# A change to a kernel

A Trainium2 kernel in Tile. Each change is traced through the code before it is run; then its result is given, and at the end why.

## The inputs

From the reference program:

~~~python
D_MODEL = 1024
BATCH = 1
SEQ = 1024
DEPTH = 1
MIX_WIDTH = D_MODEL
HEAD_DIM = 64
N_HEADS = (MIX_WIDTH // 2) // HEAD_DIM
N_KV_HEADS = 2
ATTN_WIDTH = N_HEADS * HEAD_DIM
KV_WIDTH = N_KV_HEADS * HEAD_DIM
CONV_CH = MIX_WIDTH - ATTN_WIDTH
CONV_GROUPS = CONV_CH // HEAD_DIM
CONV_W = 31
IN_WIDTH = ATTN_WIDTH + 2 * KV_WIDTH + 2 * CONV_CH
Q_BLOCK = 128
GRID_W = 64
ROPE_THETA = 10000.0
ROPE_AXIS_DIM = HEAD_DIM // 2
N_KEYS = 128
N_EXPERTS = N_KEYS * N_KEYS
PEER_HEADS = 8
PEER_DQ = 256
PEER_TOPK = 16
TOKEN_CHUNK = 128
EPS = 1e-6
kernel_name = "hybrid_conv_gqa_peer_encoder"
_drawn_inputs = setup_inputs
def setup_inputs(seed: int = 0) -> dict:
    key = jax.random.key(seed)
    ks = jax.random.split(key, 16)
    f32 = jnp.float32
    nrm = lambda k, shp, sc: jax.random.normal(k, shp, f32) * sc
    return {
        "x": nrm(ks[0], (BATCH, SEQ, D_MODEL), 1.0),
        "norm1_g": 1.0 + nrm(ks[1], (D_MODEL,), 0.02),
        "w_in": nrm(ks[2], (D_MODEL, IN_WIDTH), D_MODEL ** -0.5),
        "q_norm_g": 1.0 + nrm(ks[3], (HEAD_DIM,), 0.02),
        "k_norm_g": 1.0 + nrm(ks[4], (HEAD_DIM,), 0.02),
        "conv_dw": nrm(ks[5], (CONV_W, 1, CONV_CH), CONV_W ** -0.5),
        "conv_b": nrm(ks[6], (CONV_CH,), 0.01),
        "conv_ln_g": 1.0 + nrm(ks[7], (CONV_CH,), 0.02),
        "conv_ln_b": nrm(ks[8], (CONV_CH,), 0.01),
        "w_out": nrm(ks[9], (MIX_WIDTH, D_MODEL), MIX_WIDTH ** -0.5),
        "norm2_g": 1.0 + nrm(ks[10], (D_MODEL,), 0.02),
        "peer_wq": nrm(ks[11], (D_MODEL, PEER_HEADS * PEER_DQ), D_MODEL ** -0.5),
        "peer_keys": nrm(ks[12], (2, N_KEYS, PEER_DQ // 2), (PEER_DQ // 2) ** -0.5),
        "peer_u": nrm(ks[13], (N_EXPERTS, D_MODEL), D_MODEL ** -0.5),
        "peer_v": nrm(ks[14], (N_EXPERTS, D_MODEL), 0.3),
        "final_g": 1.0 + nrm(ks[15], (D_MODEL,), 0.02),
    }
def setup_inputs(seed=0):
    import zlib
    import numpy as np
    out = dict(_drawn_inputs(seed))
    spreads = {}
    factors = {'norm1_g': 3.265,
     'q_norm_g': 8.0,
     'k_norm_g': 8.0,
     'conv_b': 14.269,
     'conv_ln_g': 11.79,
     'conv_ln_b': 23.676,
     'norm2_g': 9.994,
     'final_g': 8.215}
    for name, (base, spread) in spreads.items():
        noise = np.random.default_rng([zlib.crc32(name.encode()), seed]).standard_normal(out[name].shape)
        drawn = base * np.exp(spread * noise) if base else spread * noise
        out[name] = __import__('jax').numpy.asarray(drawn.astype(out[name].dtype))
    for name, factor in factors.items():
        out[name] = (out[name] * factor).astype(out[name].dtype)
    return out
~~~

## The kernel

This version passes the check below. Parts that the changes do not touch are left out, as marked.

~~~python
from contextlib import ExitStack
import numpy as np
import concourse.bass as bass
import concourse.tile as tile
from concourse import mybir
import concourse._compat as _compat
def _warn_once_fixed(msg, *args, **kwargs):
    kwargs.pop("level", None)
_compat.warn_once_per_call_stack = _warn_once_fixed
_compat.log.warn_once_per_call_stack = _warn_once_fixed
try:
    import concourse.bass as _b
    _b.log.warn_once_per_call_stack = _warn_once_fixed
except Exception:
    pass
F32 = mybir.dt.float32
F32R = mybir.dt.float32r
BF = mybir.dt.bfloat16
I32 = mybir.dt.int32
U32 = mybir.dt.uint32
AF = mybir.ActivationFunctionType
ALU = mybir.AluOpType
AX = mybir.AxisListType
PSUM = bass.MemoryType.PSUM
RIGHT = "right"
DRAM = bass.MemoryType.DRAM
P = 128
D = 1024
T = 1024
NT = T // P
DC = D // P
NH = 8
HD = 64
CW = 31
PAD = (CW - 1) // 2
NCT = 4
PH = 8
NK = 128
KK = 16
EPS = 1e-6
NEG = -3.4028234663852886e38
NB = [KK // (a + 1) for a in range(KK)]
NCAND = sum(NB)
NG = 3
TB = 32
GCH = 4
NPERS = 4
K0 = 40
WIN = 2
NVI = 5
KW = 3.5
KB = 1.6
MAN = True
NROW = 5
# ... lines 55 to 60 stand in the diff
    V, A, G, PE, SY = nc.vector, nc.scalar, nc.gpsimd, nc.tensor, nc.sync
    def f(ap):
        return ap.bitcast(F32)
    def bc(ap, n, axis):
        s = list(ap.shape)
        return ap.unsqueeze(axis).to_broadcast(s[:axis] + [n] + s[axis:])
    def row(name):
        a = I[name]
        return bass.AP(tensor=a.tensor, offset=a.offset, ap=[[0, P], [1, a.shape[-1]]])
    def chain(*gens):
        for g_ in gens:
            yield from g_
    const = ctx.enter_context(tc.tile_pool(name="const", bufs=1))
    small = ctx.enter_context(tc.tile_pool(name="small", bufs=4))
    dram = ctx.enter_context(tc.tile_pool(name="dram", bufs=1, space=DRAM))
    ident = const.tile([P, P], F32, name="ident")
    SY.dma_start(ident[:], I["ident"])
    ones = const.tile([P, P], F32, name="ones")
    V.memset(ones[:], 1.0)
    mhalf = const.tile([P, 16], F32, name="mhalf")
    V.memset(mhalf[:], -0.5)
    def rpow(dst, src, n, scale):
        m = small.tile([P, 16], F32, name="rp")
        G.tensor_scalar(m[:, :n], src, scale, EPS, op0=ALU.mult, op1=ALU.add)
        G.tensor_tensor(dst, m[:, :n], mhalf[:, :n], op=ALU.pow)
    def rms_scale(src, junk):
        ss = small.tile([P, 1], F32, name="ss")
        A.activation(junk, src, AF.Square, accum_out=ss[:])
        rs = small.tile([P, 1], F32, name="rs")
        rpow(rs[:], ss[:], 1, 1.0 / D)
        return rs
    def split(hi, lo, src, hi_eng=A, lo_eng=V):
        if hi_eng is A:
            A.copy(hi, src)
        else:
            hi_eng.tensor_copy(hi, src)
        lo_eng.tensor_tensor(lo, src, f(hi), op=ALU.subtract)
    def mm3(ps, ah, al, bh, bl, start, stop):
        PE.matmul(ps, ah, bh, start=start, stop=False)
        PE.matmul(ps, ah, bl, start=False, stop=False)
        PE.matmul(ps, al, bh, start=False, stop=stop)
    with ExitStack() as fr:
        qk = fr.enter_context(tc.tile_pool(name="qk", bufs=1))
        Q = qk.tile([P, NT, NH * HD], F32, name="Q")
        KP = qk.tile([P, 2, T], F32R, name="KP")
        VV = qk.tile([P, NT, 2 * HD], F32, name="VV")
        cw = qk.tile([P, NCT, CW], F32, name="cw")
        cvec = qk.tile([P, 3, NCT], F32, name="cvec")
        y = [qk.tile([P, T], F32, name=f"y{c}") for c in range(NCT)]
# ... lines 110 to 215 stand in the diff
                a = I[nm]
                SY.dma_start(gq[:, 2 * j, :], row(nm))
# ... lines 218 to 288 stand in the diff
            SY.dma_start(dbg["VV"], VV[:])
            for c in range(NCT):
# ... lines 291 to 418 stand in the diff
                if h == NH - 1:
                    rz = small.tile([P, NH], F32, name="rz")
                    V.reciprocal(rz[:], sums_[t][:])
                    mo = b_.tile([P, NH, HD], F32, name="mo", tag="mo", bufs=2)
                    V.tensor_tensor(mo[:], po[:].rearrange("p (h d) -> p h d", d=HD), bc(rz[:], HD, 2), op=ALU.mult)
# ... lines 424 to 442 stand in the diff
    if dbg is not None and "x2" in dbg:
        SY.dma_start(dbg["x2"].rearrange("(t p) d -> p t d", p=P), X[:])
    if dbg is not None and dbg.get("stop") == "front":
        for t in range(NT):
            SY.dma_start(out[t * P:(t + 1) * P, :], X[:, t, :])
        ctx.close()
        return
    ND = NT - NG
    TD = ND * P
    SD = dram.tile([NT, P, 2 * PH, NK], F32, name="SD")
    GD = dram.tile([max(TD // TB, 1), P, NK, TB], F32, name="GD")
    HDm = dram.tile([K0, P, TD], F32, name="HDm")
    HND = dram.tile([max(NG, 1), P, D], F32, name="HND")
    gp = ctx.enter_context(tc.tile_pool(name="gp", bufs=1))
    h_ = ExitStack()
    hp_ = h_.enter_context(tc.tile_pool(name="hnp", bufs=1))
    HN = [hp_.tile([P, DC, TD], F32R, name=f"HN{p}") for p in range(2)]
    u_ = ExitStack()
    tk = u_.enter_context(tc.tile_pool(name="tk", bufs=1))
    up = u_.enter_context(tc.tile_pool(name="up", bufs=1))
    psu = u_.enter_context(tc.tile_pool(name="psU", bufs=1, space=PSUM))
    ge, gg = {}, {}
    iota = tk.tile([P, NK], F32, name="iota")
    SY.dma_start(iota[:], I["iota"])
    keys = up.tile([P, 2, NK], F32, name="keys")
    SY.dma_start(keys[:], I["keysT"])
    HG = [up.tile([P, DC, NG * P], F32R, name=f"HG{p}") for p in range(2)] if NG else None
    def hnorm(t, wp, g2):
        h = wp.tile([P, D], F32, name="hn", tag="hn", bufs=2)
        rs = rms_scale(X[:, t, :], h[:])
        V.scalar_tensor_tensor(h[:], X[:, t, :], rs[:], g2[:], op0=ALU.mult, op1=ALU.mult)
        if t < NG:
            A.dma_start(HND[t], h[:])
        if dbg is not None and "hn" in dbg:
            SY.dma_start(dbg["hn"][t * P:(t + 1) * P, :], h[:])
        dst, o = (HG, t * P) if t < NG else (HN, (t - NG) * P)
        for q4 in range(2):
            pt = psu.tile([P, 4, P], F32, name="ptH", tag="g", bufs=2)
            for j in range(4):
                PE.transpose(pt[:, j, :], h[:, (q4 * 4 + j) * P:(q4 * 4 + j + 1) * P], ident[:])
            split(dst[0][:, q4 * 4:q4 * 4 + 4, o:o + P], dst[1][:, q4 * 4:q4 * 4 + 4, o:o + P], pt[:])
    with tc.tile_pool(name="wp", bufs=1) as wp:
        g2 = wp.tile([P, D], F32, name="g2")
        SY.dma_start(g2[:], row("norm2_g"))
        for t in (*range(NG, NT), *range(NG)):
            hnorm(t, wp, g2)
    gb = u_.enter_context(tc.tile_pool(name="gb", bufs=1))
    cuts = [(a, b) for a, b in (((0, 3), (3, ND - 3)) if ND in (5, 6) else [(a, min(4, ND - a)) for a in range(0, ND, 4)])]
    groups = [(HN, a, NG + a, b) for a, b in cuts] + ([(HG, 0, 0, NG)] if NG else [])
    blocks = [(g, blk) for g in groups for blk in range(2 * PH)]
    wst = {}
    def wload(b):
        if b < len(blocks):
            raw = up.tile([P, DC, P], F32, name="wqr", tag="raw", bufs=2)
            SY.dma_start(raw[:], I["peer_wq"][blocks[b][1]])
            wst["raw", b] = raw
    def wsplit(b):
        if b < len(blocks):
            hi = up.tile([P, DC, P], F32R, name="wqh", tag="uh", bufs=2)
# ... lines 502 to 504 left out
    def wmat(b):
        (src, o, t0, n), blk = blocks[b]
        N = n * P
        hi, lo = wst.pop(("w", b))
        pq = psu.tile([P, 2, 512], F32, name="pqT", tag="h", bufs=2)
        for dc in range(DC):
# ... lines 511 to 540 left out
    TT, VI, SS = {}, {}, {}
    def sload(t, hd):
        s_ = tk.tile([P, 2, NK], F32, name="s", tag="s", bufs=3)
        SY.dma_start(s_[:], SD[t, :, 2 * hd:2 * hd + 2, :])
        SS[t, hd] = s_
    def topk1(t, hd):
# ... lines 547 to 550 left out
        s_ = SS.pop((t, hd))
        for half in range(2):
            top16(s_[:, half, :], NK, v[:, half, hd, :], ix[:, half, hd, :])
    def topk2(t):
# ... lines 555 to 558 left out
        cs = tk.tile([P, PH, NCAND], F32, name="cs", tag="cs", bufs=1)
        ci = tk.tile([P, PH, NCAND], F32, name="ci", tag="ci", bufs=1)
        for (dst, src) in ((cs, v), (ci, xf)):
# ... lines 562 to 615 left out
        else:
# ... lines 617 to 621 left out
            pt = psu.tile([P, 3, P], F32, name="ptT", tag="s", bufs=2)
# ... lines 623 to 657 left out
    class Gather:
        def __init__(self):
            self.seq = [(ph, t, k) for t in range(NG) for ph in (0, 1) for k in range(P)]
            self.ni = self.nc = 0
            self.rows = {}
            self.hh, self.aa = {}, {}
# ... lines 664 to 670 left out
        def adv(self, n=1):
            for _ in range(n):
                if self.nc >= len(self.seq):
                    return
                while self.ni < len(self.seq) and self.ni < self.nc + NROW:
                    self.issue()
                ph, t, k = self.seq[self.nc]
                r = self.rows.pop(self.nc)
                self.nc += 1
                if ph == 0:
                    if k == 0:
                        self.h = rp.tile([P, D], F32, name="hng", tag="hng", bufs=1)
                        SY.dma_start(self.h[:], HND[t])
                        self.hh[t] = gp.tile([P, P], F32, name=f"hh{t}")
                    jk = rp.tile([P, D], BF, name="gjk", tag="gjk", bufs=1)
                    V.scalar_tensor_tensor(jk[:], r[:], 1.0, self.h[:], op0=ALU.mult, op1=ALU.mult,
                                           accum_out=self.hh[t][:, k:k + 1])
                    if k == P - 1:
                        aa = gp.tile([P, P], F32, name=f"aa{t}")
                        A.activation(aa[:], self.hh[t][:], AF.Gelu_apprx_tanh)
                        V.tensor_tensor(aa[:], aa[:], gg[t][:], op=ALU.mult)
                        self.aa[t] = aa
                else:
                    V.scalar_tensor_tensor(X[:, t, :], r[:], self.aa[t][:, k:k + 1], X[:, t, :], op0=ALU.mult, op1=ALU.add)
# ... lines 695 to 699 left out
    RAW = {}
    def uload(i, pool, bufs):
        raw = pool.tile([P, DC, P], F32, name="ur", tag="raw", bufs=bufs)
        SY.dma_start(raw[:], I["peer_uT"][i])
        RAW["u", i] = raw
    def usplit(i, pool):
        raw = RAW.pop(("u", i))
# ... lines 707 to 712 left out
        for dc in range(d0, d1):
# ... lines 714 to 734 left out
    def kprefetch():
        n1 = sum(1 for k in klist[:ks["i"]] if k[0] == "1")
# ... lines 737 to 788 left out
    with tc.manual_schedule():
# ... lines 790 to 812 left out
        def ustep():
# ... lines 814 to 816 left out
            sg = ust["seg"]
# ... lines 818 to 848 left out
    rp = ctx.enter_context(tc.tile_pool(name="rp", bufs=1, side=RIGHT))
    with ExitStack() as vs:
        vp = vs.enter_context(tc.tile_pool(name="vp", bufs=1))
        psv = vs.enter_context(tc.tile_pool(name="psV", bufs=1, space=PSUM))
# ... lines 853 to 871 left out
        def vload(i):
            raw = vp.tile([P, D], F32, name="vr", tag="raw", bufs=RB)
            SY.dma_start(raw[:], I["peer_v"][i * P:(i + 1) * P, :])
            RAW["v", i] = raw
        def vsplit(i):
            raw = RAW.pop(("v", i))
# ... lines 878 to 907 left out
        def rotate(w, i):
# ... lines 909 to 913 left out
            pr = psv.tile([P, 512], F32, name="prot", tag="r", bufs=2)
# ... lines 915 to 974 left out
def host_arrays(inputs):
# ... lines 976 to 999 left out
    cs = np.cos(ang.astype(np.float64)).astype(np.float32)
    sn = np.sin(ang.astype(np.float64)).astype(np.float32)
    C = np.concatenate([cs, cs], -1).reshape(T, HD)
    S = np.concatenate([-sn, sn], -1).reshape(T, HD)
# ... lines 1004 to 1016 left out
~~~

## The check

Each version is built for the chip and then run in the instruction-level simulator with its race detector on. The run must end, and the outputs must be finite and agree with the reference within bounds. A version can fail by a data race, a semaphore race, a deadlock, NaN or inf, wrong values, a read of memory that it has not written, or a refusal by the build. The simulator fills memory that was never written with NaN and refuses most reads of bytes that still belong to an earlier tile. Tile gives a tile its slot at its first write; tiles of one tag take their slots in the order in which the code first writes them, while other ready work may be reordered; a deadlock over slots is found when the kernel is built.

## Change 1, to the kernel above

~~~diff
--- before.py
+++ after.py
@@ -55,6 +55,10 @@
 PGAT = 0
 RB = 4
 NACT = 0
+RH = 4
+CP1 = 4
+CP2 = 3
+CV2 = 2
 def peer_block(tc, I, out, dbg=None):
     nc = tc.nc
     ctx = ExitStack()
@@ -110,106 +114,193 @@
         cv = fr.enter_context(tc.tile_pool(name="cv", bufs=4))
         cm_ = fr.enter_context(tc.tile_pool(name="cm", bufs=1))
         hp = [None] * NCT
-        def conv_tile(c):
-            if c < 3:
-                V.tensor_scalar(y[c][:], hp[c][:, 0:T], cw[:, c, 0:1], cvec[:, 0, c:c + 1], op0=ALU.mult, op1=ALU.add)
+        def taps_v(c):
+            V.tensor_scalar(y[c][:], hp[c][:, 0:T], cw[:, c, 0:1], cvec[:, 0, c:c + 1], op0=ALU.mult, op1=ALU.add)
+            yield
+            for w in range(1, CW):
+                V.scalar_tensor_tensor(y[c][:], hp[c][:, w:w + T], cw[:, c, w:w + 1], y[c][:],
+                                       op0=ALU.mult, op1=ALU.add)
                 yield
-                for w in range(1, CW):
-                    V.scalar_tensor_tensor(y[c][:], hp[c][:, w:w + T], cw[:, c, w:w + 1], y[c][:],
-                                           op0=ALU.mult, op1=ALU.add)
+        def taps_p(c):
+            A.activation(y[c][:], hp[c][:, 0:T], AF.Identity, bias=cvec[:, 0, c:c + 1], scale=cw[:, c, 0:1])
+            yield
+            for w in range(1, CW):
+                for o in (0, 512):
+                    m = cm_.tile([P, 512], F32, name="cm", tag="cm", bufs=2)
+                    A.activation(m[:], hp[c][:, w + o:w + o + 512], AF.Copy, scale=cw[:, c, w:w + 1])
+                    G.tensor_tensor(y[c][:, o:o + 512], y[c][:, o:o + 512], m[:], op=ALU.add)
                     yield
-            else:
-                A.activation(y[c][:], hp[c][:, 0:T], AF.Identity, bias=cvec[:, 0, c:c + 1], scale=cw[:, c, 0:1])
-                for w in range(1, CW):
-                    for o in (0, 512):
-                        m = cm_.tile([P, 512], F32, name="cm", tag="cm", bufs=2)
-                        A.activation(m[:], hp[c][:, w + o:w + o + 512], AF.Copy, scale=cw[:, c, w:w + 1])
-                        G.tensor_tensor(y[c][:, o:o + 512], y[c][:, o:o + 512], m[:], op=ALU.add)
-                    yield
-        sides = []
-        class Side:
-            def __init__(self, gen):
-                self.gen, self.done = gen, False
+        class Steps:
+            def __init__(self):
+                self.q = []
+            def add(self, gen):
+                self.q.append(gen)
             def adv(self, n):
-                for _ in range(n):
-                    if not self.done and next(self.gen, "end") == "end":
-                        self.done = True
+                while n > 0 and self.q:
+                    if next(self.q[0], "end") == "end":
+                        self.q.pop(0)
+                    else:
+                        n -= 1
+        ct_v, ct_p = Steps(), Steps()
         with ExitStack() as st:
             a_ = st.enter_context(tc.tile_pool(name="A", bufs=1))
             ps = st.enter_context(tc.tile_pool(name="psA", bufs=2, space=PSUM))
-            g1 = a_.tile([P, D], F32, name="g1")
+            st.enter_context(tc.manual_schedule())
+            g1 = a_.tile([P, D], F32, name="g1", tag="wqkv", bufs=8)
             gq = a_.tile([P, 4, HD], F32, name="gq")
-            HT = [[a_.tile([P, 2, 512], F32R, name=f"HT{p}_{i}", tag="hT", bufs=16) for i in range(8)] for p in range(2)]
+            HT = [[a_.tile([P, 4, 512], F32R, name=f"HT{p}_{i}") for i in range(4)] for p in range(2)]
+            raws = {}
             def hT(p, dc, t0, n):
                 th, o = divmod(t0, 512)
-                return HT[p][th * 4 + dc // 2][:, dc % 2, o:o + n]
-            def prep(t):
-                h = a_.tile([P, D], F32, name="h", tag="h", bufs=2)
-                SY.dma_start(h[:], I["x"][t * P:(t + 1) * P, :])
-                if t == 0:
-                    SY.dma_start(g1[:], row("norm1_g"))
-                jk = a_.tile([P, D], BF, name="jk", tag="jk", bufs=1)
+                return HT[p][th * 2 + dc // 4][:, dc % 4, o:o + n]
+            def load(key):
+                r = a_.tile([P, D], F32, name="h", tag="h", bufs=RH)
+                if key[0] == "x":
+                    SY.dma_start(r[:], I["x"][key[1] * P:(key[1] + 1) * P, :])
+                elif key[0] == "ag":
+                    SY.dma_start(r[:].rearrange("p (c n) -> p c n", c=DC), I["w_ag"][key[1]])
+                else:
+                    SY.dma_start(r[:, :768], I["w_qkv"][:, key[1], :])
+                raws[key] = r
+            order = [("x", 0), ("x", 1), ("ag", 7), ("x", 2), ("ag", 3), ("x", 3), ("x", 4), ("x", 5), ("x", 6), ("x", 7)]
+            order += [("ag", b) for c in (0, 1, 2) for b in (NCT + c, c)]
+            order += [("q", j) for j in range(DC)]
+            ol = dict(i=0)
+            def more(n=1):
+                for _ in range(n):
+                    if ol["i"] < len(order):
+                        load(order[ol["i"]])
+                        ol["i"] += 1
+            def prep_a(t):
+                h = raws[("x", t)]
+                jk = a_.tile([P, D], BF, name="jk", tag="jk", bufs=2)
                 rs = rms_scale(h[:], jk[:])
                 V.scalar_tensor_tensor(h[:], h[:], rs[:], g1[:], op0=ALU.mult, op1=ALU.mult)
+            def prep_b(t):
+                h = raws.pop(("x", t))
+                th, o = divmod(t * P, 512)
                 for q4 in range(2):
-                    pt = ps.tile([P, 4, P], F32, name="ptA", tag="t")
+                    pt = ps.tile([P, 4, P], F32, name="ptA", tag="t", bufs=4)
                     for j in range(4):
                         dc = q4 * 4 + j
                         PE.transpose(pt[:, j, :], h[:, dc * P:(dc + 1) * P], ident[:])
-                    for j in range(2):
-                        dc = q4 * 4 + 2 * j
-                        th, o = divmod(t * P, 512)
-                        split(HT[0][th * 4 + dc // 2][:, :, o:o + P], HT[1][th * 4 + dc // 2][:, :, o:o + P],
-                              pt[:, 2 * j:2 * j + 2, :])
-            PQ = {}
-            def qkv(t):
-                pq = ps.tile([P, 768], F32, name="pq", tag="big")
+                    split(HT[0][th * 2 + q4][:, :, o:o + P], HT[1][th * 2 + q4][:, :, o:o + P], pt[:])
+                more()
+            WAG, WQ, PA = {}, {}, {}
+            def wsplit_ag(b, lo_eng=V):
+                raw = raws.pop(("ag", b))
+                hl = [a_.tile([P, DC, P], F32R, name="wag", tag="wqkv", bufs=8) for _ in range(2)]
+                split(hl[0][:], hl[1][:], raw[:].rearrange("p (c n) -> p c n", c=DC), lo_eng=lo_eng)
+                WAG[b] = hl
+                more()
+            def wsplit_q(j, lo_eng):
+                if j % 2 == 0:
+                    WQ[j // 2] = [a_.tile([P, 2, 768], F32R, name=f"wq{p}{j}", tag="wqkv", bufs=8) for p in range(2)]
+                hl = WQ[j // 2]
+                raw = raws.pop(("q", j))
+                split(hl[0][:, j % 2, :], hl[1][:, j % 2, :], raw[:, :768], lo_eng=lo_eng)
+                more()
+            def ag_mm(c, th, k):
+                if k == 1:
+                    PA[c, th] = ps.tile([P, 2, 512], F32, name="pa", tag="big", bufs=2)
+                w = WAG[k * NCT + c]
                 for dc in range(DC):
-                    for st3 in range(3):
-                        for (n0, n1) in ((0, 512), (512, 768)):
-                            PE.matmul(pq[:, n0:n1], hT((0, 0, 1)[st3], dc, t * P, P),
-                                      WQ[(0, 1, 0)[st3]][dc // 2][:, dc % 2, n0:n1],
-                                      start=dc == 0 and st3 == 0, stop=dc == DC - 1 and st3 == 2)
-                PQ[t] = pq
-            KR = {}
-            def rope_(t):
-                pq = PQ.pop(t)
-                rope = a_.tile([P, 4, HD], F32, name="rope", tag="rope", bufs=2)
-                SY.dma_start(rope[:, 0:2, :], I["rope"][t])
+                    mm3(PA[c, th][:, k, :], w[0][:, dc, :], w[1][:, dc, :],
+                        hT(0, dc, th * 512, 512), hT(1, dc, th * 512, 512), dc == 0, dc == DC - 1)
+            def ag_sg(c, th):
+                sg = a_.tile([P, 512], F32, name="sg", tag="jk", bufs=2)
+                A.activation(sg[:], PA[c, th][:, 1, :], AF.Sigmoid)
+                PA[c, th] = (PA[c, th], sg)
+            def ag_mul(c, th):
+                pa, sg = PA.pop((c, th))
+                if th == 0:
+                    hp[c] = cv.tile([P, T + 2 * PAD], F32, name=f"hp{c}", tag="hp")
+                    V.memset(hp[c][:, :PAD], 0.0)
+                    V.memset(hp[c][:, PAD + T:], 0.0)
+                V.tensor_tensor(hp[c][:, PAD + th * 512:PAD + (th + 1) * 512], pa[:, 0, :], sg[:], op=ALU.mult)
+            PK, PQ, NQ, KR = {}, {}, {}, {}
+            def kv_mm(t, dcs=range(DC)):
+                if dcs[0] == 0:
+                    PK[t] = ps.tile([P, 512], F32, name="pkv", tag="t", bufs=4)
+                for dc in dcs:
+                    for s3 in range(3):
+                        PE.matmul(PK[t][:, :256], hT((0, 0, 1)[s3], dc, t * P, P), WQ[dc // 2][(0, 1, 0)[s3]][:, dc % 2, 512:768],
+                                  start=dc == 0 and s3 == 0, stop=dc == DC - 1 and s3 == 2)
+            def q_mm(t, dcs=range(DC)):
+                if dcs[0] == 0:
+                    PQ[t] = ps.tile([P, 2, 512], F32, name="pq", tag="big", bufs=2)
+                for dc in dcs:
+                    for s3 in range(3):
+                        PE.matmul(PQ[t][:, 0, :], hT((0, 0, 1)[s3], dc, t * P, P), WQ[dc // 2][(0, 1, 0)[s3]][:, dc % 2, 0:512],
+                                  start=dc == 0 and s3 == 0, stop=dc == DC - 1 and s3 == 2)
+            RP = {}
+            def rope_ld(t):
+                r = a_.tile([P, 4, HD], F32, name="rope", tag="rope", bufs=2)
+                SY.dma_start(r[:, 0:2, :], I["rope"][t])
+                RP[t] = r
+            def rope_w(t):
+                r = RP[t]
                 for cs in range(2):
-                    G.tensor_tensor(rope[:, 2 + cs, :], rope[:, cs, :], gq[:, 2 + cs, :], op=ALU.mult)
-                    G.tensor_tensor(rope[:, cs, :], rope[:, cs, :], gq[:, cs, :], op=ALU.mult)
-                sq = a_.tile([P, 640], F32, name="sq", tag="nq", bufs=2)
-                A.activation(sq[:], pq[:, :640], AF.Square)
+                    G.tensor_tensor(r[:, 2 + cs, :], r[:, cs, :], gq[:, 2 + cs, :], op=ALU.mult)
+                for cs in range(2):
+                    G.tensor_tensor(r[:, cs, :], r[:, cs, :], gq[:, cs, :], op=ALU.mult)
+            def norm1(t, src, nh, tag):
+                sq = a_.tile([P, nh * HD], F32, name="sq", tag=tag, bufs=RH if tag == "h" else 3)
+                A.activation(sq[:], src, AF.Square)
                 ss = small.tile([P, 10], F32, name="ss10")
-                V.tensor_reduce(ss[:], sq[:].rearrange("p (h d) -> p h d", d=HD), axis=AX.X, op=ALU.add)
+                V.tensor_reduce(ss[:, :nh], sq[:].rearrange("p (h d) -> p h d", d=HD), axis=AX.X, op=ALU.add)
                 rs10 = small.tile([P, 10], F32, name="rs10")
-                rpow(rs10[:], ss[:], 10, 1.0 / HD)
-                n = a_.tile([P, 10, HD], F32, name="nq", tag="nq", bufs=2)
-                V.tensor_tensor(n[:], pq[:, :640].rearrange("p (h d) -> p h d", d=HD), bc(rs10[:], HD, 2), op=ALU.mult)
-                A.copy(VV[:, t, :], pq[:, 640:768])
-                t2 = a_.tile([P, 10, HD], F32, name="t2", tag="nq", bufs=2)
+                rpow(rs10[:, :nh], ss[:, :nh], nh, 1.0 / HD)
+                NQ[t, nh] = rs10
+            def norm2(t, src, nh, tag, cs, dst):
+                rs10 = NQ.pop((t, nh))
+                rope = RP[t]
+                n = a_.tile([P, nh, HD], F32, name="h", tag=tag, bufs=RH if tag == "h" else 3)
+                V.tensor_tensor(n[:], src.rearrange("p (h d) -> p h d", d=HD), bc(rs10[:, :nh], HD, 2), op=ALU.mult)
+                t2 = a_.tile([P, nh, HD], F32, name="t2", tag=tag, bufs=RH if tag == "h" else 3)
+                for half in range(2):
+                    o = t2[:].rearrange("p h (a b c) -> p h a b c", a=2, b=2)[:, :, :, half, :]
+                    i0 = n[:].rearrange("p h (a b c) -> p h a b c", a=2, b=2)[:, :, :, 1 - half, :]
+                    i1 = rope[:, cs + 1, :].rearrange("p (a b c) -> p a b c", a=2, b=2)[:, :, half, :]
+                    V.tensor_tensor(o, i0, bc(i1, nh, 1), op=ALU.mult)
+                G.tensor_tensor(n[:], n[:], bc(rope[:, cs, :], nh, 1), op=ALU.mult)
+                G.tensor_tensor(dst, n[:], t2[:], op=ALU.add)
+            def k1(t):
+                norm1(t, PK[t][:, 0:128], 2, "nk")
+                A.copy(VV[:, t, :], PK[t][:, 128:256])
+            def k2(t):
                 kr = a_.tile([P, 2, HD], F32, name="kr", tag="kr", bufs=2)
-                for (h0, nh, cs, dst) in ((8, 2, 2, kr[:]), (0, 8, 0, Q[:, t, :].rearrange("p (h d) -> p h d", d=HD))):
-                    nn = n[:, h0:h0 + nh, :]
-                    for half in range(2):
-                        o = t2[:, h0:h0 + nh, :].rearrange("p h (a b c) -> p h a b c", a=2, b=2)[:, :, :, half, :]
-                        i0 = nn.rearrange("p h (a b c) -> p h a b c", a=2, b=2)[:, :, :, 1 - half, :]
-                        i1 = rope[:, cs + 1, :].rearrange("p (a b c) -> p a b c", a=2, b=2)[:, :, half, :]
-                        V.tensor_tensor(o, i0, bc(i1, nh, 1), op=ALU.mult)
-                    G.tensor_tensor(dst, nn, bc(rope[:, cs, :], nh, 1), op=ALU.mult)
-                    G.tensor_tensor(dst, dst, t2[:, h0:h0 + nh, :], op=ALU.add)
+                norm2(t, PK.pop(t)[:, 0:128], 2, "nk", 2, kr[:])
                 KR[t] = kr
-            def ktrans(t):
+            def k3(t):
                 kr = KR.pop(t)
-                pk = ps.tile([P, 4, P], F32, name="pk", tag="t")
                 kd = a_.tile([P, 2, 2, HD], F32, name="kd", tag="kd", bufs=1)
                 V.tensor_copy(kd[:], bc(kr[:], 2, 2))
+                pk = ps.tile([P, 4, P], F32, name="pk", tag="t", bufs=4)
                 for kv in range(2):
                     PE.transpose(pk[:, kv, :], kd[:, kv].rearrange("p a b -> p (a b)"), ident[:])
                 dst = KP[:, :, t * P:(t + 1) * P]
                 A.copy(dst, pk[:, 0:2, :])
                 V.tensor_tensor(dst[HD:], pk[HD:, 0:2, :], f(dst[HD:]), op=ALU.subtract)
+            def q1(t):
+                norm1(t, PQ[t][:, 0, :], 8, "h")
+            def q2(t):
+                norm2(t, PQ.pop(t)[:, 0, :], 8, "h", 0, Q[:, t, :].rearrange("p (h d) -> p h d", d=HD))
+                RP.pop(t)
+            more(2)
+            SY.dma_start(g1[:], row("norm1_g"))
+            more(RH - 2)
+            prep_a(0)
+            prep_a(1)
+            prep_b(0)
+            wsplit_ag(7, G)
+            prep_a(2)
+            prep_b(1)
+            wsplit_ag(3, G)
+            prep_a(3)
+            prep_b(2)
+            prep_a(4)
+            prep_b(3)
             SY.dma_start(cw[:], I["conv_w"])
             SY.dma_start(cvec[:], I["conv_vec"])
             for j, nm in enumerate(["q_norm_g", "k_norm_g"]):
@@ -218,71 +309,102 @@
                 for b4 in range(4):
                     SY.dma_start(gq[:, 2 * j + 1, b4 * 16:b4 * 16 + 16],
                                  bass.AP(tensor=a.tensor, offset=a.offset + (b4 ^ 1) * 16, ap=[[0, P], [1, 16]]))
+            ag_mm(3, 0, 1)
+            prep_a(5)
+            prep_b(4)
+            ag_mm(3, 0, 0)
+            ag_sg(3, 0)
+            prep_a(6)
+            prep_b(5)
+            prep_a(7)
+            prep_b(6)
+            prep_b(7)
+            ag_mul(3, 0)
             V.tensor_scalar(gq[:, 0:2, :], gq[:, 0:2, :], HD ** -0.5, None, op0=ALU.mult)
-            WAG = {}
-            def load_ag(c):
-                w = []
-                for blk in (c, NCT + c):
-                    hl = [a_.tile([P, DC, P], F32R, name="wag", tag="wqkv", bufs=8) for _ in range(2)]
-                    for d0 in range(0, DC, 4):
-                        raw = a_.tile([P, 4, P], F32, name="wr2", tag="wraw", bufs=1)
-                        SY.dma_start(raw[:], I["w_ag"][blk, :, d0:d0 + 4, :])
-                        split(hl[0][:, d0:d0 + 4, :], hl[1][:, d0:d0 + 4, :], raw[:])
-                    w.append(hl)
-                WAG[c] = w
-            def aggate(c):
-                w = WAG.pop(c)
-                hpc = cv.tile([P, T + 2 * PAD], F32, name=f"hp{c}", tag="hp")
-                V.memset(hpc[:, :PAD], 0.0)
-                V.memset(hpc[:, PAD + T:], 0.0)
-                hp[c] = hpc
+            ag_mm(3, 1, 1)
+            wsplit_ag(4, G)
+            ag_mm(3, 1, 0)
+            ag_sg(3, 1)
+            wsplit_ag(0, G)
+            ag_mul(3, 1)
+            WAG.pop(3), WAG.pop(7)
+            ct_v.add(taps_v(3))
+            seq = [0, 1, 2]
+            for ci_, c in enumerate(seq):
+                nb_ = [4 + seq[ci_ + 1], seq[ci_ + 1]] if ci_ < 2 else []
                 for th in range(2):
-                    pa = ps.tile([P, 2, 512], F32, name="pa", tag="big")
-                    for k in range(2):
-                        for dc in range(DC):
-                            mm3(pa[:, k, :], w[k][0][:, dc, :], w[k][1][:, dc, :],
-                                hT(0, dc, th * 512, 512), hT(1, dc, th * 512, 512), dc == 0, dc == DC - 1)
-                    sg = a_.tile([P, 512], F32, name="sg", tag="jk", bufs=1)
-                    A.activation(sg[:], pa[:, 1, :], AF.Sigmoid)
-                    V.tensor_tensor(hpc[:, PAD + th * 512:PAD + (th + 1) * 512], pa[:, 0, :], sg[:], op=ALU.mult)
-            prep(0)
-            load_ag(3)
-            for t in range(1, NT):
-                prep(t)
-            load_ag(0)
-            aggate(3)
-            load_ag(1)
-            side3 = Side(conv_tile(3))
-            side3.adv(8)
-            aggate(0)
-            load_ag(2)
-            sides.append(Side(conv_tile(0)))
-            sides[0].adv(16)
-            side3.adv(8)
-            aggate(1)
-            sides.append(Side(conv_tile(1)))
-            sides[0].adv(16)
-            sides.pop(0)
-            side3.adv(8)
-            aggate(2)
-            sides.append(Side(conv_tile(2)))
-            sides[0].adv(20)
-            side3.adv(100)
-            WQ = [[a_.tile([P, 2, 768], F32R, name=f"wq{p}{j}", tag="wqkv", bufs=8) for j in range(4)] for p in range(2)]
-            for j in range(DC):
-                raw = a_.tile([P, 768], F32, name="wraw", tag="wraw", bufs=1)
-                SY.dma_start(raw[:], I["w_qkv"][:, j, :])
-                split(WQ[0][j // 2][:, j % 2, :], WQ[1][j // 2][:, j % 2, :], raw[:], lo_eng=V if j % 2 == 0 else G)
-            for t in range(NT + 2):
-                if t < NT:
-                    qkv(t)
-                if 0 <= t - 2 < NT:
-                    ktrans(t - 2)
-                if t < NT:
-                    rope_(t)
-                    sides[0].adv(4)
-                    if sides[0].done:
-                        sides.pop(0)
+                    for k in (1, 0):
+                        ag_mm(c, th, k)
+                        if th == 1 and k == 1 and nb_:
+                            wsplit_ag(nb_[0])
+                        if th == 0 and k == 1 and ci_ == 2:
+                            wsplit_q(0, V)
+                            wsplit_q(1, G)
+                        if th == 1 and k == 1 and ci_ == 2:
+                            wsplit_q(2, V)
+                            wsplit_q(3, G)
+                        if th == 1 and k == 0 and nb_:
+                            wsplit_ag(nb_[1])
+                        if k == 0:
+                            ag_sg(c, th)
+                            ct_v.adv(1)
+                            ag_mul(c, th)
+                            ct_v.adv(2)
+                        else:
+                            ct_v.adv(3)
+                        ct_p.adv(CP1)
+                WAG.pop(c), WAG.pop(c + 4)
+                (ct_p if ci_ == 0 else ct_v).add((taps_p if ci_ == 0 else taps_v)(c))
+            lo4, hi4 = range(0, 4), range(4, 8)
+            rope_ld(0)
+            rope_ld(1)
+            for t in (0, 1):
+                kv_mm(t, lo4)
+                q_mm(t, lo4)
+            for j in range(4, 8):
+                wsplit_q(j, V if j % 2 == 0 else G)
+            for t in (0, 1):
+                kv_mm(t, hi4)
+                q_mm(t, hi4)
+            def tile_ew(t):
+                rope_w(t)
+                k1(t)
+                q1(t)
+                k2(t)
+                ct_v.adv(CV2)
+                q2(t)
+                ct_p.adv(CP2)
+                if t + 2 < NT:
+                    rope_ld(t + 2)
+            tile_ew(0)
+            for t in range(2, NT):
+                if t < 6:
+                    kv_mm(t)
+                    k3(t - 2)
+                    q_mm(t)
+                    tile_ew(t - 1)
+                elif t == 6:
+                    kv_mm(6)
+                    k3(4)
+                    tile_ew(5)
+                    kv_mm(7)
+                    k3(5)
+                    q_mm(6)
+                    rope_w(6)
+                    k1(6)
+                    k2(6)
+                    rope_w(7)
+                    k1(7)
+                    k2(7)
+                    k3(6)
+                else:
+                    q1(6)
+                    q_mm(7)
+                    k3(7)
+                    q2(6)
+                    ct_v.adv(2)
+                    q1(7)
+                    q2(7)
         if dbg is not None and "Q" in dbg:
             SY.dma_start(dbg["Q"], Q[:])
             SY.dma_start(dbg["KP"], f(KP[:]))
@@ -291,128 +413,180 @@
                 SY.dma_start(dbg["hp"][c], hp[c][:])
         xp = ctx.enter_context(tc.tile_pool(name="xp", bufs=1, side=RIGHT))
         X = xp.tile([P, NT, D], F32, name="X")
-        for t in range(NT):
-            SY.dma_start(X[:, t, :], I["x"][t * P:(t + 1) * P, :])
         with ExitStack() as st:
             b_ = st.enter_context(tc.tile_pool(name="B", bufs=1))
             ps = st.enter_context(tc.tile_pool(name="psB", bufs=1, space=PSUM))
-            def layernorm_units():
+            st.enter_context(tc.manual_schedule())
+            def side_bank(name):
+                return ps.tile([P, 512], F32, name=name, tag="x", bufs=1)
+            def layernorm_steps():
                 avg = b_.tile([P, P], F32, name="avg")
                 V.memset(avg[:], 1.0 / 512)
                 vv = small.tile([P, NT], F32, name="vv")
                 for th in range(2):
                     s_ = slice(th * 512, th * 512 + 512)
-                    pm = ps.tile([P, 512], F32, name="pm", tag="pt", bufs=3)
+                    yield "p"
+                    pm = side_bank("pm")
                     for c in range(NCT):
                         PE.matmul(pm[:], avg[:], y[c][:, s_], start=c == 0, stop=c == NCT - 1)
-                    for c in range(NCT):
-                        V.tensor_tensor(y[c][:, s_], y[c][:, s_], pm[:], op=ALU.subtract)
-                    yield
                     sqs = []
                     for c in range(NCT):
+                        yield "c" if c % 2 == 0 else "q"
+                        V.tensor_tensor(y[c][:, s_], y[c][:, s_], pm[:], op=ALU.subtract)
                         q_ = b_.tile([P, 512], F32, name="csq", tag="csq", bufs=4)
                         A.activation(q_[:], y[c][:, s_], AF.Square)
                         sqs.append(q_)
-                    pv = ps.tile([P, 512], F32, name="pv", tag="pt", bufs=3)
+                    yield "p"
+                    pv = side_bank("pv")
                     for t4 in range(4):
                         for c in range(NCT):
                             PE.matmul(pv[:, 2 * t4:2 * t4 + 2], sqs[c][:, t4 * P:(t4 + 1) * P], ones[:, 0:2],
                                       start=c == 0, stop=c == NCT - 1)
+                    yield "c"
                     V.tensor_copy(vv[:, th * 4:th * 4 + 4], pv[:, 0:8].rearrange("p (a b) -> p a b", b=2)[:, :, 0])
-                    yield
                 rv = small.tile([P, NT], F32, name="rv")
                 rpow(rv[:], vv[:], NT, 1.0 / 512)
                 for th in range(2):
                     s_ = slice(th * 512, th * 512 + 512)
-                    pr = ps.tile([P, 512], F32, name="pr", tag="pt", bufs=3)
+                    yield "c"
+                    dgs = []
                     for t4 in range(4):
-                        dg = b_.tile([P, P], F32, name="dg", tag="dg", bufs=2)
+                        dg = b_.tile([P, P], F32, name="dg", tag="dg", bufs=4)
                         V.tensor_scalar(dg[:], ident[:], rv[:, th * 4 + t4:th * 4 + t4 + 1], None, op0=ALU.mult)
-                        PE.matmul(pr[:, t4 * P:(t4 + 1) * P], ones[:], dg[:], start=True, stop=True)
+                        dgs.append(dg)
+                    yield "p"
+                    pr = side_bank("pr")
+                    for t4 in range(4):
+                        PE.matmul(pr[:, t4 * P:(t4 + 1) * P], ones[:], dgs[t4][:], start=True, stop=True)
                     for c in range(NCT):
+                        yield "c" if c % 2 == 0 else "q"
                         V.tensor_tensor(y[c][:, s_], y[c][:, s_], pr[:], op=ALU.mult)
+                for th in range(2):
+                    s_ = slice(th * 512, th * 512 + 512)
+                    yield "c"
+                    for c in range(NCT):
                         A.activation(y[c][:, s_], y[c][:, s_], AF.Silu, bias=cvec[:, 2, c:c + 1], scale=cvec[:, 1, c:c + 1])
-                    yield
             WO = {}
-            def load_wo(c, pool, tag, bufs):
+            def wo_load(c):
                 raw = b_.tile([P, D], F32, name="woraw", tag="woraw", bufs=2)
                 SY.dma_start(raw[:], I["w_out"][c])
+                WO[c] = raw
+            def wo_split(c, pool, tag, bufs, lo_eng=G):
                 hl = [pool.tile([P, D], F32R, name=f"wo{c}{p}", tag=tag, bufs=bufs) for p in range(2)]
-                split(hl[0][:], hl[1][:], raw[:], lo_eng=G)
+                split(hl[0][:], hl[1][:], WO[c][:], lo_eng=lo_eng)
                 WO[c] = hl
             def outproj(t, src):
                 mT = [b_.tile([P, 4, P], F32R, name=f"mT{p}", tag=f"mT{p}", bufs=2) for p in range(2)]
                 if src is None:
                     c0 = 4
                     for c in range(NCT):
+                        if c % 2 == 0:
+                            yield "q"
                         split(mT[0][:, c, :], mT[1][:, c, :], y[c][:, t * P:(t + 1) * P])
                 else:
                     c0 = 0
-                    pt = ps.tile([P, 4, P], F32, name="pmT", tag="pt", bufs=3)
+                    yield "p"
+                    pt = ps.tile([P, 4, P], F32, name="pmT", tag="x", bufs=1)
                     for j in range(4):
                         PE.transpose(pt[:, j, :], src[:, j * P:(j + 1) * P], ident[:])
+                    yield "c"
                     split(mT[0][:], mT[1][:], pt[:])
                 for n0 in (0, 512):
-                    po = ps.tile([P, 512], F32, name="pwo", tag="pt", bufs=3)
+                    yield "p"
+                    po = side_bank("pwo")
                     for c in range(4):
                         mm3(po[:], mT[0][:, c, :], mT[1][:, c, :], WO[c0 + c][0][:, n0:n0 + 512], WO[c0 + c][1][:, n0:n0 + 512],
                             c == 0, c == 3)
+                    yield "c"
                     V.tensor_tensor(X[:, t, n0:n0 + 512], X[:, t, n0:n0 + 512], po[:], op=ALU.add)
-                    yield
-            def conv_side():
-                for s_ in sides:
-                    yield from s_.gen
-                yield from layernorm_units()
-                for c in (6, 7):
-                    load_wo(c, cv, "hp", 4)
-                    yield
+            def conv_steps():
+                yield from layernorm_steps()
+                yield "q"
+                wo_load(6)
+                wo_load(7)
+                yield "q"
+                wo_split(6, cv, "hp", 4)
+                yield "q"
+                wo_split(7, cv, "hp", 4)
                 for t in range(NT):
                     yield from outproj(t, None)
-            for c in (0, 1, 2, 3, 4, 5):
-                load_wo(c, b_, "wo", 12)
-            cside = Side(conv_side())
             units = [(t, h) for t in range(NT) for h in range(NH)]
-            qT, Pm_, sums_, po_ = {}, {}, {}, {}
+            NU = len(units)
+            QD, qT, Pm_, PT_, sums_, po_, S_ = {}, {}, {}, {}, {}, {}, {}
             pend = []
-            def stage1(t, h):
+            side = dict(gen=None, need=None, conv=None, started=False)
+            def slot(s):
+                if side["gen"] is None:
+                    if pend:
+                        side["gen"] = pend.pop(0)
+                    elif side["conv"] is not None:
+                        side["gen"] = side["conv"]
+                        if side["need"] is None and side["started"]:
+                            side["need"] = side["cneed"]
+                    else:
+                        return
+                    if side["need"] is None:
+                        side["need"] = next(side["gen"])
+                        if side["gen"] is side["conv"]:
+                            side["started"] = True
+                if side["need"] == s:
+                    side["need"] = next(side["gen"], None)
+                    if side["need"] is None:
+                        if side["gen"] is side["conv"]:
+                            side["conv"] = None
+                        side["gen"] = None
+            def qd_copy(g):
+                t, h = units[4 * g]
+                qd = b_.tile([P, 4, 2, HD], F32, name="qd", tag="qd", bufs=2)
+                A.copy(qd[:], bc(Q[:, t, h * HD:(h + 4) * HD].rearrange("p (h d) -> p h d", d=HD), 2, 2))
+                QD[g] = qd
+            def qt_make(g):
+                qd = QD.pop(g)
+                pt = ps.tile([P, 4, P], F32, name="ptq", tag="pt", bufs=2)
+                for j in range(4):
+                    PE.transpose(pt[:, j, :], qd[:, j].rearrange("p a b -> p (a b)"), ident[:])
+                qh = b_.tile([P, 4, P], F32R, name="qh", tag="qh", bufs=2)
+                ql = b_.tile([P, 4, P], F32R, name="ql", tag="ql", bufs=2)
+                split(qh[:], ql[:], pt[:])
+                qT[g] = (qh, ql)
+            def s_mm(u):
+                t, h = units[u]
                 kv = h // (NH // 2)
-                if h % 4 == 0:
-                    ptq = ps.tile([P, 4, P], F32, name="ptq", tag="pt", bufs=3)
-                    qh = b_.tile([P, 4, P], F32R, name="qh", tag="qh", bufs=2)
-                    ql = b_.tile([P, 4, P], F32R, name="ql", tag="ql", bufs=2)
-                    qd = b_.tile([P, 4, 2, HD], F32, name="qd", tag="qd", bufs=2)
-                    A.copy(qd[:], bc(Q[:, t, h * HD:(h + 4) * HD].rearrange("p (h d) -> p h d", d=HD), 2, 2))
-                    for j in range(4):
-                        PE.transpose(ptq[:, j, :], qd[:, j].rearrange("p a b -> p (a b)"), ident[:])
-                    split(qh[:], ql[:], ptq[:])
-                    qT[t, kv] = (qh, ql)
-                if h == 0:
-                    sums_[t] = small.tile([P, NH], F32, name="sums")
-                qh, ql = qT[t, kv]
+                qh, ql = qT[u // 4]
                 S = ps.tile([P, T], F32, name="S", tag="S", bufs=2)
                 for n0 in (0, 512):
                     PE.matmul(S[:, n0:n0 + 512], qh[:, h % 4, :], KP[:, kv, n0:n0 + 512], start=True, stop=False)
                     PE.matmul(S[:, n0:n0 + 512], ql[:, h % 4, :], KP[:, kv, n0:n0 + 512], start=False, stop=True)
+                S_[u] = S
+            def s_exp(u):
+                t, h = units[u]
+                S = S_.pop(u)
+                if h == 0:
+                    sums_[t] = small.tile([P, NH], F32, name="sums")
                 mx = small.tile([P, 1], F32, name="mx")
                 V.tensor_reduce(mx[:], S[:], axis=AX.X, op=ALU.max, negate=True)
                 Pm = b_.tile([P, T], F32, name="Pm", tag="Pm", bufs=2)
                 A.activation(Pm[:], S[:], AF.Exp, bias=mx[:], accum_out=sums_[t][:, h:h + 1])
-                Pm_[t, h] = Pm
-            def stage2(t, h):
-                kv = h // (NH // 2)
-                Pm = Pm_.pop((t, h))
-                if h == 0:
-                    po_[t] = ps.tile([P, NH * HD], F32, name="po", tag="po", bufs=1)
-                po = po_[t]
+                Pm_[u] = Pm
+            def p_tr(u):
+                Pm = Pm_.pop(u)
                 PT = b_.tile([P, NT, P], F32, name="PT", tag="PT", bufs=2)
                 for q4 in range(2):
-                    pt = ps.tile([P, 4, P], F32, name="ptP", tag="pt", bufs=3)
+                    pt = ps.tile([P, 4, P], F32, name="ptP", tag="pt", bufs=2)
                     for j in range(4):
                         PE.transpose(pt[:, j, :], Pm[:, (q4 * 4 + j) * P:(q4 * 4 + j + 1) * P], ident[:])
                     if q4 == 0:
                         A.copy(PT[:, 0:4, :], pt[:])
                     else:
                         V.tensor_copy(PT[:, 4:8, :], pt[:])
+                PT_[u] = PT
+            def pv(u):
+                t, h = units[u]
+                kv = h // (NH // 2)
+                PT = PT_.pop(u)
+                if h == 0:
+                    po_[t] = ps.tile([P, NH * HD], F32, name="po", tag="po", bufs=1)
+                po = po_[t]
                 for kt in range(NT):
                     PE.matmul(po[:, h * HD:(h + 1) * HD], PT[:, kt, :], VV[:, kt, kv * HD:(kv + 1) * HD],
                               start=kt == 0, stop=kt == NT - 1)
@@ -424,19 +598,45 @@
                     if dbg is not None and "att" in dbg:
                         SY.dma_start(dbg["att"][t], mo[:].rearrange("p a b -> p (a b)"))
                     pend.append(outproj(t, mo[:].rearrange("p a b -> p (a b)")))
-            stage1(*units[0])
-            for i in range(len(units)):
-                if i + 1 < len(units):
-                    stage1(*units[i + 1])
-                stage2(*units[i])
-                if pend and units[i][1] in (1, 3):
-                    if next(pend[0], "end") == "end":
-                        pend.pop(0)
-                cside.adv(1)
-            cside.adv(1000)
-            for g_ in pend:
-                for _ in g_:
-                    pass
+            wo_load(0)
+            wo_load(1)
+            for t in range(NT):
+                SY.dma_start(X[:, t, :], I["x"][t * P:(t + 1) * P, :])
+            qd_copy(0)
+            qt_make(0)
+            s_mm(0)
+            s_mm(1)
+            s_exp(0)
+            s_exp(1)
+            for u in range(NU + 1):
+                slot("c")
+                if u < NU:
+                    p_tr(u)
+                g = (u + 4) // 4
+                if u % 4 == 0 and 4 * g < NU:
+                    qd_copy(g)
+                if u + 2 < NU:
+                    s_mm(u + 2)
+                if u % 4 == 1 and 4 * g < NU and (u + 3) // 4 == g:
+                    qt_make(g)
+                slot("p")
+                if u > 0:
+                    pv(u - 1)
+                if u + 2 < NU:
+                    s_exp(u + 2)
+                if u < 6:
+                    wo_split(u, b_, "wo", 12)
+                    if u + 2 < 6:
+                        wo_load(u + 2)
+                ct_v.adv(1)
+                if u % 2 == 0:
+                    ct_p.adv(1)
+                if not ct_v.q and not ct_p.q and not side["started"] and side["conv"] is None:
+                    side["conv"] = conv_steps()
+                slot("q")
+            while side["gen"] is not None or pend or side["conv"] is not None:
+                for s in "cpq":
+                    slot(s)
             if dbg is not None and "y" in dbg:
                 for c in range(NCT):
                     SY.dma_start(dbg["y"][c], y[c][:])
~~~

### Trace

1. Inventory, in diff order.
   - Constants RH=4, CP1=4, CP2=3, CV2=2.
   - `conv_tile` and `Side` become `taps_v`, `taps_p` and `Steps`, on y, hp and tag "cm".
   - Stage A enters `tc.manual_schedule()`. g1 moves into tag "wqkv" (8), raw loads share tag "h" (4), PSUM has "t" (4) and "big" (2). It adds split k/q projections and tag "nk" (3), and raises "jk" to 2.
   - Stage B also enters manual scheduling. PSUM becomes S 2, pt 2, po 1, x 1. Side work runs through `slot`. X loads move inside, "dg" goes to 4, and "mo" keeps bufs=2.

2. PSUM and SBUF space. A has "t" 4 banks plus "big" 2 × 2 = 4, making 8. B has S 2 × 2, pt 2, po 1, x 1, making 8. In SBUF, HT stays 64 KiB. Old g1+h+jk+wraw+nq is 4+8+2+3+5 = 22 KiB; new h+jk+nk is 16+4+1.5 = 21.5 KiB. Stage B gains 1 KiB in dg. Space is no problem.

3. Tag "wqkv". Does a ninth tile wait on a later reader? g1 plus wag 7, 3, 4 are seven tiles; `wsplit_ag(0, G)` writes the eighth and ninth. g1's last read is in `prep_a(7)`, written earlier. Blocks 5 and 1 take the slots of 7 and 3, whose last matmuls are in `ag_mm(3, 1, 0)` and `ag_mm(3, 1, 1)`. Blocks 6 and 2 take those of 4 and 0. WQ[0], WQ[1] take 5 and 1; WQ[2], WQ[3] take 6 and 2 after `ag_mm(2, 1, 0)`. Never more than eight live.

4. Tag "h". The first four loads are x0, x1, ag7, x2. Each `more()` follows the last read of a popped tile: ag3 after `prep_b(0)`, x3 after `wsplit_ag(7, G)`, x4 after `prep_b(1)`. After `prep_b(7)` the live tiles are ag4, ag0, ag5, ag1. At the end q4..q7 are live, split before `tile_ew(0)`. Each later `q1`/`q2` needs three tiles. Every key is loaded before its use.

5. Tag "jk", two slots. `ag_sg(3, 0)` leaves sg live until `ag_mul(3, 0)`, after `prep_a(6)` and `prep_a(7)`. Does jk of tile 7 find a slot? sg holds one; jk of tile 6 has only its activation as accessor and is released before. Slots come from a free pool, so the second slot serves both.

6. K/Q work. `PK[t][:, :256]` reads columns 512:768 of the weights, so 0:128 is k and 128:256 is v, matching the old 512:640 and 640:768. PK and PQ sit in separate banks, so their open accumulation groups do not clear one another's bits; the Trainium skill's PSUM page puts that clear at bank × quadrant. kr has two buffers: kr6 and kr7 are made after `k3(5)` reads kr5. The rope of tile 7 is loaded at the end of `tile_ew(5)`, after tile 5's last use. GpSimd touches only SBUF operands here, as that page's PSUM rule demands.

7. Tap counts. taps_v has 31 yields, three channels give 93. In A: c=0, 1, 2 advance 12 each, so 36 (31 of channel 3, 5 of channel 1, whose hp exists by then). `tile_ew` runs for tiles 0..5 at CV2=2, adding 12, and t=7 adds 2: 50. Left: 43. taps_p has 61 yields; A consumes 32 + 18 = 50, leaving 11, finished by u=22.

8. Stage B: when does the conv side work begin? `ct_v.adv(1)` takes yields at u=0..42; at u=43 it meets the end and pops. So `side["conv"] = conv_steps()` happens at u=43. `outproj(4)` was appended at u=40 (pv(39)); its steps p, c, p, c, p, c run at u=41 p, 42 c, 42 p, 43 c, 43 p, 44 c, and gen becomes None. At u=44 `slot("p")` finds pend empty and takes conv.

9. How long does conv hold `side["gen"]`? gen is reset only when `next(side["gen"], None)` returns None, so no pending outproj can interrupt. Its steps: each mean/variance half is p c q c q p c, taking u=44..48 and 48..52. The scale halves are c p c q c q: 53..55 and 56..58. Silu runs at u=59 and 60. wo_load is at 60 q, the splits at 61 q and 62 q. The first `outproj(t, None)` does its two q steps at 63 and 64. Eight conv outprojs therefore remain almost whole for the closing while loop.

10. What happens to "mo" meanwhile? `mo = b_.tile([P, NH, HD], F32, name="mo", tag="mo", bufs=2)` is written when h is 7, in `pv(u - 1)`: mo5 at u=48, mo6 at u=56, mo7 at u=64. mo's reader is `PE.transpose(pt[:, j, :], src[:, ...])` inside the generator appended to pend. The generators of tiles 5 and 6 have not started: conv holds gen. At u=64 both slots hold unread tiles, and mo7 is the third.

11. Can mo5 still be read? Its transposes are written only after conv ends, in `while side["gen"] is not None or pend or side["conv"] is not None`. Before that stand eight conv outprojs, whose `split` lo halves and `X` additions run on VectorE behind the mo7 multiply; their matmuls on TensorE need those lo halves. Under the manual schedule entered for this stage, with instructions kept as written, VectorE stops at mo7, TensorE stops at the conv matmuls, and mo5's transposes stand behind those. The cycle closes through the slot of mo5.

12. Earlier mo tiles are fine: mo0..mo4 are drained within five trips of being appended, as step 8 shows for tile 4. The old loop drained pend at h of 1 and 3 independently of `cside`, so conv could not starve it; that independence is gone.

13. Remaining places. woraw: loads u+2 follow split u; 6 and 7 load at u=60. WO tiles 6 and 7 fill the four "hp" slots after all taps. "x" holds one live bank since only one generator runs. csq and dg have four slots for four live tiles. S: `s_mm(u + 2)` follows `s_exp(u)`, written two trips earlier, so two suffice. PT: two are live, p_tr(u) before pv(u-1), fitting two.

14. Weighing. Stage A's numbers and slots close. The mo tag is fatal if `manual_schedule` keeps the written order, which its use here implies though its definition is unseen; a reordering scheduler could move the transposes ahead. The forecast is a deadlock over the two "mo" slots at the third waiting tile, found when the kernel is built.

Verdict before the run: it deadlocks (chance of passing: 10 in 100).

### Result

The version deadlocked.

~~~text
DeadlockException: Deadlock detected!
Tile mo_4384 (needed by I-4385, InstTensorTensor from kernel.py::597) is waiting for a slot of tag 'mo' (without tag= or offset=, a tile's tag is its name) of pool 'B' (bufs=2); all of that tag's slots are held by mo_3804, mo_4136.
Tile mT0_4456 (needed by I-4458, InstTensorCopy from kernel.py::98) is waiting for a slot of tag 'mT0' (without tag= or offset=, a tile's tag is its name) of pool 'B' (bufs=2); all of that tag's slots are held by mT0_4347, mT0_4418.
If the tiles on a line above must be live at the same time, raise bufs= for their tag or give some of them another tag.
  line 1213, in kernel: with tile.TileContext(nc) as tc:
~~~

## Trying a fix

Steps 9 to 11 found it: `mo_4384`, at line 597, is the third waiting tile, and `mo_3804` and `mo_4136` hold both slots, unread behind `conv`. `mT0_4456` waits in consequence. `slot` must park `conv` at a bank boundary; the never-set `cneed` fits, without more SBUF.

~~~diff
--- before.py
+++ after.py
@@ -517,4 +517,6 @@
             side = dict(gen=None, need=None, conv=None, started=False)
             def slot(s):
+                if pend and side["gen"] is not None and side["gen"] is side["conv"] and side["need"] == "p":
+                    side["cneed"], side["gen"], side["need"] = side["need"], None, None
                 if side["gen"] is None:
                     if pend:
~~~

By the slot order, mo5 is transposed at u=51 and mo6 at u=59, so mo7 at u=64 finds a slot. Every parked `p` step opens a new `x` bank after the previous bank's last reader is written, and a parked outproj holds only one of two `mT` slots. No space is added. The remaining risk is a slot or value fault elsewhere that this deadlock hid; the counts make passing likely. Chance of passing: 84 in 100.

The patched version passed the check.

The run confirms that reading waiting tiles before `conv_steps()` continues removes the deadlock, and that no second fault shows; the patched version was not run on a chip. The trips u=51 and u=59 agree with the slot order, but the run does not print them. The patch cures the fault and adds no slot. It gives up only that conv work runs unbroken: from the "p" step at u=51 on, its steps come later.

## Why change 1 failed

The deciding rule, from the trace's conditions and the message, is that a third tile of a tag with bufs=2 waits until one of the first two has had its last use, here the transposes that read it. Where each engine's instructions keep their written order, a reader written behind work on its own engine that waits, directly or through its inputs, for the third tile cannot free the slot. Before the change, the loop drained `pend` at h of 1 and 3 apart from `cside`, so no long generator stood before those transposes. The written order alone did not keep two slots enough there: a tile took three `next` calls and each trip over eight heads gave two, so mo6 was written at i=55 and mo4's transposes at i=57. That stage did not enter `tc.manual_schedule()`, so ready work could be reordered. The change took that freedom away too.

On a chip. The build stops while the instructions are being ordered, so no program exists and nothing reaches a chip.

The trace in hindsight. Steps 8 to 11 decided it; the recounts u=43, 44, 48, 56 and 64 hold. Step 3 is false: blocks "7 and 3, whose last matmuls are in `ag_mm(3, 1, 0)` and `ag_mm(3, 1, 1)`" has the pair swapped: `w = WAG[k * NCT + c]` gives block 7 to k=1 and block 3 to k=0. Its slot conclusion stands. Step 11 is loose in putting the "`split` lo halves" of all "eight conv outprojs" behind mo7: those of the first for c=0 and 1 are written at u=63, before it; c=2 and 3 suffice. That step also guessed what `manual_schedule` does; the result settles that nothing moved mo5's transposes ahead far enough to free its slot.

To carry over. When deferred work is fed through one generator slot, count how many tiles its waiting readers keep alive while a long generator holds the slot, and compare that with the tag's bufs.
